# MLP down projection: seven-product scheme for the right-hand columns in the last feed-forward piece, relu-square moved to ScalarE, reordered final accumulation and norm

A Trainium2 kernel in Tile, reviewed for correctness before it was run.

## The reference

~~~python
import jax, jax.numpy as jnp
from jax import lax
import numpy as np
D_MODEL = 2048
BATCH = 1
SEQ = 256
DEPTH = 1
N_META = 16
POOL_WIDTH = D_MODEL // 2
POOL_WINDOWS = (2, 4, 8, 16)
N_POOL_GROUPS = len(POOL_WINDOWS)
POOL_GROUP_DIM = POOL_WIDTH // N_POOL_GROUPS
CONV_WIDTH = D_MODEL // 2
CONV_KERNEL = 31
D_FF = 4 * D_MODEL
IN_COLS = POOL_WIDTH + 2 * CONV_WIDTH + 2 * D_MODEL
RMS_EPS = 1e-6
LN_EPS = 1e-5
kernel_name = "hybrid_pool_conformer_gated_block"
def rms_norm(x, g):
    xf = x.astype(jnp.float32)
    y = xf * lax.rsqrt(jnp.mean(xf * xf, axis=-1, keepdims=True) + RMS_EPS)
    return (y * g.astype(jnp.float32)).astype(x.dtype)
def layer_norm(x, g, b):
    xf = x.astype(jnp.float32)
    mu = jnp.mean(xf, axis=-1, keepdims=True)
    var = jnp.mean(jnp.square(xf - mu), axis=-1, keepdims=True)
    y = (xf - mu) * lax.rsqrt(var + LN_EPS)
    return (y * g.astype(jnp.float32) + b.astype(jnp.float32)).astype(x.dtype)
def causal_multiscale_pool(z, w_grp, scale):
    B, L, _ = z.shape
    zf = z.astype(jnp.float32).reshape(B, L, N_POOL_GROUPS, POOL_GROUP_DIM)
    cs = jnp.cumsum(zf, axis=1)
    pos = jnp.arange(L)
    means = []
    for g, w in enumerate(POOL_WINDOWS):
        csg = cs[:, :, g]
        lag = jnp.pad(csg[:, : L - w], ((0, 0), (w, 0), (0, 0)))
        cnt = jnp.minimum(pos + 1, w).astype(jnp.float32)[None, :, None]
        means.append((csg - lag) / cnt)
    pooled = jnp.stack(means, axis=2)
    d = (pooled - zf).astype(z.dtype)
    y = jnp.einsum('blgc,gcd->blgd', d, w_grp).reshape(B, L, POOL_WIDTH)
    return y * scale
def conformer_conv(v, gate, w_dw, b_dw, ln_g, ln_b):
    a = v * jax.nn.sigmoid(gate)
    c = lax.conv_general_dilated(
        a, w_dw[:, None, :], window_strides=(1,),
        padding=[(CONV_KERNEL - 1, 0)],
        dimension_numbers=('NWC', 'WIO', 'NWC'),
        feature_group_count=CONV_WIDTH) + b_dw
    return jax.nn.silu(layer_norm(c, ln_g, ln_b))
def setup_inputs(seed: int = 0) -> dict:
    key = jax.random.key(seed)
    ks = jax.random.split(key, 24)
    f32 = jnp.float32
    n = lambda k, shape, s: jax.random.normal(k, shape, f32) * s
    gain = lambda k, shape: 1.0 + 0.05 * jax.random.normal(k, shape, f32)
    return {
        "x": jax.random.normal(ks[0], (BATCH, SEQ, D_MODEL), f32),
        "meta": n(ks[1], (N_META, D_MODEL), 1.0),
        "g_pre_mix": gain(ks[2], (DEPTH, D_MODEL)),
        "w_in": n(ks[3], (DEPTH, D_MODEL, IN_COLS), D_MODEL ** -0.5),
        "w_pool_grp": n(ks[4], (DEPTH, N_POOL_GROUPS, POOL_GROUP_DIM, POOL_GROUP_DIM), POOL_GROUP_DIM ** -0.5),
        "pool_scale": gain(ks[5], (DEPTH, POOL_WIDTH)),
        "w_pool_out": n(ks[6], (DEPTH, POOL_WIDTH, D_MODEL), POOL_WIDTH ** -0.5),
        "w_dw": n(ks[7], (DEPTH, CONV_KERNEL, CONV_WIDTH), CONV_KERNEL ** -0.5),
        "b_dw": n(ks[8], (DEPTH, CONV_WIDTH), 0.02),
        "conv_ln_g": gain(ks[9], (DEPTH, CONV_WIDTH)),
        "conv_ln_b": n(ks[10], (DEPTH, CONV_WIDTH), 0.02),
        "w_conv_out": n(ks[11], (DEPTH, CONV_WIDTH, D_MODEL), CONV_WIDTH ** -0.5),
        "w_o": n(ks[12], (DEPTH, D_MODEL, D_MODEL), D_MODEL ** -0.5),
        "g_post_mix": gain(ks[13], (DEPTH, D_MODEL)),
        "g_pre_mlp": gain(ks[14], (DEPTH, D_MODEL)),
        "w_up": n(ks[15], (DEPTH, D_MODEL, D_FF), D_MODEL ** -0.5),
        "w_down": n(ks[16], (DEPTH, D_FF, D_MODEL), D_FF ** -0.5),
        "g_post_mlp": gain(ks[17], (DEPTH, D_MODEL)),
    }
def reference(x, meta, g_pre_mix, w_in, w_pool_grp, pool_scale, w_pool_out,
              w_dw, b_dw, conv_ln_g, conv_ln_b, w_conv_out, w_o, g_post_mix,
              g_pre_mlp, w_up, w_down, g_post_mlp):
    B = x.shape[0]
    meta_b = jnp.broadcast_to(meta[None].astype(x.dtype), (B, N_META, D_MODEL))
    h = jnp.concatenate([meta_b, x], axis=1)
    splits = np.cumsum([POOL_WIDTH, CONV_WIDTH, CONV_WIDTH, D_MODEL]).tolist()
    for l in range(DEPTH):
        u = rms_norm(h, g_pre_mix[l])
        proj = u @ w_in[l]
        z_pool, v_conv, g_conv, gate_a, gate_b = jnp.split(proj, splits, axis=-1)
        y_a = causal_multiscale_pool(z_pool, w_pool_grp[l], pool_scale[l]) @ w_pool_out[l]
        y_b = conformer_conv(v_conv, g_conv, w_dw[l], b_dw[l],
                             conv_ln_g[l], conv_ln_b[l]) @ w_conv_out[l]
        m = jax.nn.sigmoid(gate_a) * y_a + jax.nn.sigmoid(gate_b) * y_b
        h = h + rms_norm(m @ w_o[l], g_post_mix[l])
        u = rms_norm(h, g_pre_mlp[l])
        f = jnp.square(jax.nn.relu(u @ w_up[l])) @ w_down[l]
        h = h + rms_norm(f, g_post_mlp[l])
    return h[:, N_META:]
_drawn_inputs = setup_inputs
def setup_inputs(seed=0):
    import zlib
    import numpy as np
    out = dict(_drawn_inputs(seed))
    spreads = {}
    factors = {'b_dw': 3.682, 'conv_ln_b': 6.905}
    for name, (base, spread) in spreads.items():
        noise = np.random.default_rng([zlib.crc32(name.encode()), seed]).standard_normal(out[name].shape)
        drawn = base * np.exp(spread * noise) if base else spread * noise
        out[name] = __import__('jax').numpy.asarray(drawn.astype(out[name].dtype))
    for name, factor in factors.items():
        out[name] = (out[name] * factor).astype(out[name].dtype)
    return out
~~~

## The kernel before

This version passed the check below.

Parts that the change does not touch are left out, as marked.

~~~python
import heapq
import itertools
from contextlib import ExitStack
import concourse.bass as bass
import concourse.tile as tile
from concourse import mybir
from concourse.masks import make_identity
from concourse._compat import with_exitstack
F32 = mybir.dt.float32
F32R = mybir.dt.float32r
AF = mybir.ActivationFunctionType
ALU = mybir.AluOpType
PSUM = bass.MemoryType.PSUM
P = 128
CK = 4
CW = 512
RMS_EPS = 1e-6
LN_EPS = 1e-5
ADDS_FOR = {"P5": ("B11", "B12"), "P6": ("B11", "B22"), "P7": ("B12", "B22"), "P4": ("B11", "B21"),
            "Q5": ("C11", "C12"), "Q6": ("C11", "C22"), "Q7": ("C12", "C22"), "Q4": ("C11", "C21")}
PIECE_SUMS = ('P5 P6 Q4 Q5', 'P6 P7 Q5', 'P4 P5 P6', 'P5 P6')
FIRST_PIECE = "U1a0 U1a1 U1b0 U1b1 Q1 U0a0+ P1 U0a1+ P2 U0b0+ Q5 P5 Q7 P6 Q2 P3 P7 U0b1+ Q6 Q3 Q4 P4"
PIECE = "U1a0 Q1 U1a1 U1b0 U1b1 P1 U0a0+ Q5 U0a1+ Q7 P5 Q3 P6 U0b0+ P3 Q6 P7 U0b1+ Q2 P2 P4 Q4"
NEXT_TO_LAST = "U1a0 Q1 U1a1 U1b0 U1b1 P1 U0a0+ Q5 P5 U0a1+ Q7 P6 Q3 Q6 P3 U0b0+ P7 U0b1+ P2 Q4 P4 Q2"
LAST_PIECE = "U1a0 U1a1 U1b0 U1b1 P1 X3 P5 X1 P3 P6 P2 P7 X2 X4 P4"
DUMMIES = (12, 3)
SQUARES_FROM = 5
AFTER_G0 = [("z", 0), ("z", 1), ("v", 1), ("z", 2), ("g", 1), ("v", 2), ("g", 2), ("z", 3),
            ("v", 3), ("g", 3)]
MAIN = (
    "p30 p11 p10 p00 p20 p01 fu a0P1 p31 p21 k1 a0P5 a0P6 a0P3 a0P7 a2P1 a02 a0P2 a0P4 a13 "
# ... lines 32 to 36 left out
SUMMED = {('gate0', 0): '467', ('gate0', 2): '56', ('gate1', 0): '5', ('co', 2): '456', ('o', 0): '456'}
MOVED_TAPS = {}
LOW_BY_DMA = "19 7 p30"
LAY_BEHIND = 2
class Plan:
    HOP = 0.05
    ISSUE = {"SP": (0.4, 1.09), "POOL": (1.28, 2.44)}
    LANDS = 1.13
    SHARE = {"SP": (1.0, 1.0, 1.0), "POOL": (3.55, 3.55, 3.55)}
# ... lines 46 to 59 left out
    def add(self, engine, cost, f, reads=(), writes=(), late=0.0):
        i = len(self.work)
        before = set()
        for b in reads:
# ... lines 64 to 72 left out
        for b in writes:
            self.writer[b] = i
            self.readers[b] = []
        if engine == "PE":
            before = {b for b in before if self.work[b][0] != "PE"}
        before.discard(i)
        self.work.append((engine, cost, f, sorted(before), late))
    def order(self):
# ... lines 81 to 112 left out
        def next_landing(t):
            stamp[0] += 1
            if moving:
                share = shares()
                wait = min(m[0] / share[q] for q, m in moving.items())
                push(t + max(0.0, wait) * sum(share.values()), "lands", stamp[0])
        def release(i):
            e = self.work[i][0]
# ... lines 121 to 180 left out
class LoadedPlan(Plan):
    ISSUE = {"SP": (0.4, 1.36), "POOL": (1.28, 2.05)}
    LANDS = 0.93
    SHARE = {"SP": (1.0, 2.54, 4.08), "POOL": (3.66, 3.66, 3.66)}
@with_exitstack
def hybrid_block(ctx: ExitStack, tc: tile.TileContext, ins: dict, out: bass.AP):
# ... lines 187 to 189 left out
    T, D = x.shape
    M = meta.shape[0]
    L = M + T
    NT = T // P
    KD = D // P
    w_in = ins["w_in"][0]
    w_grp = ins["w_pool_grp"][0]
    NG, GD, _ = w_grp.shape
# ... lines 198 to 203 left out
    TAPS, CC = w_dw.shape
    PW = NG * GD
    KP = PW // P
    KC = CC // P
    FF = w_up.shape[1]
    PAD = TAPS - 1 - M
    assert PAD >= 0 and KP == KC == 8
    const = ctx.enter_context(tc.tile_pool(name="const", bufs=1))
    big = ctx.enter_context(tc.tile_pool(name="big", bufs=1))
    raws = ctx.enter_context(tc.tile_pool(name="raws", bufs=3))
    parts = ctx.enter_context(tc.tile_pool(name="parts", bufs=1))
    tmp = ctx.enter_context(tc.tile_pool(name="tmp", bufs=2))
    psA = ctx.enter_context(tc.tile_pool(name="psA", bufs=6, space=PSUM))
    dram = ctx.enter_context(tc.tile_pool(name="dram", bufs=1, space=bass.MemoryType.DRAM))
    psB = ctx.enter_context(tc.tile_pool(name="psB", bufs=2, space=PSUM))
    def f32(ap):
        return ap.bitcast(F32)
    def acc_tile(name):
        return psA.tile([P, CW], F32, tag="acc", name=name)
    def misc_tile(name):
        return psB.tile([P, CW], F32, tag="misc", name=name)
# ... lines 225 to 227 left out
    LATER = (0, None)
    FETCH = (0, late)
    credit = {"us": 0.0}
    def flush(n=0):
        while len(late) > n:
            late.pop(0)()
    def drain(us=None):
        credit["us"] += us or 0.0
        while pending and (us is None or credit["us"] >= pending[0][0]):
# ... lines 237 to 248 left out
        credit["us"] = min(credit["us"], pending[0][0]) if pending else 0.0
    def columns(w, k0, nk, c0, shape=(CK, CW)):
        ck, cw = shape
        return [(w[(k0 + kc) * P:(k0 + kc + ck) * P, c0:c0 + cw]
                 .rearrange("(k p) c -> p k c", p=P), shape) for kc in range(0, nk, ck)]
    NB = D // CW
    G0 = PW + 2 * CC
    HALF = (2 * CK, CW // 2)
    HALF_CW = CW // 2
    stream = []
    FIRST = KD // HALF[0]
# ... lines 260 to 262 left out
    UP = len(stream)
    spare = {UP + 1: "s0", UP + 2: "s1"}
    PF = 2 * CW
    NP = FF // PF
# ... lines 267 to 270 left out
    LINE = 16
    PLACES = {}
    KEYS = [f"{tag}{b}" for tag in ("lo", "hi") for b in range(3)]
    ready = {}
    def part_room(key, name):
        return parts.tile([P, CK * CW + 3 * LINE], F32R, tag=key, name=name)
# ... lines 277 to 284 left out
    def open_chunk():
# ... lines 286 to 291 left out
        raw = raws.tile([P, CK * CW], F32, tag="raw", name=f"raw_{n}")
        if n in spare:
            both = big.tile([P, 2, CK * CW], F32R, tag=spare[n], name=f"parts_{n}")
# ... lines 295 to 332 left out
    ident = const.tile([P, P], F32, name="ident")
    make_identity(nc, ident)
    ones = const.tile([P, P], F32, name="ones")
    nc.gpsimd.memset(ones, 1.0)
    warm = const.tile([P, 1], F32, name="warm")
    def warm_up(func):
        nc.scalar.activation(warm, ones[:, 0:1], func)
    const.tile([P, 3 * LINE], F32, name="shift")
    x_in = big.tile([P, NT, D], F32, tag="k8", bufs=2, name="x_in")
    m_in = big.tile([M, D], F32, tag="a", name="m_in")
    xv = x.rearrange("(t p) d -> p t d", p=P)
    XB = D // CW
# ... lines 345 to 348 left out
    vecs = const.tile([P, n_cols], F32, name="vecs")
    def load_rows(queue, *names):
        rows = tmp.tile([48, P], F32, tag="g", name=f"rows_{names[0]}")
# ... lines 352 to 363 left out
    X_COLS = CW // 2
    X_BEHIND = {(0, 2): 1, (0, 4): 2, (0, 6): 3, (0, 8): 4, (1, 2): 5, (1, 4): 6, (1, 6): 7}
# ... lines 366 to 368 left out
    KM = P // M
    m_wide = tmp.tile([P, KD // KM, P], F32, tag="v", bufs=5, name="m_wide")
# ... lines 371 to 376 left out
    ssq = const.tile([P, NT + 1, XB], F32, name="ssq")
    taps_in = big.tile([TAPS, CC], F32, tag="c", name="taps_in")
# ... lines 379 to 391 left out
    PITCH = -(-L // (4 * LINE)) * 4 * LINE
    K_FIRST = 13
    class Tokens:
        shape = (P, KD, 2, L)
        def __init__(self, *tags):
            tiles = [big.tile([P, shift + (2 * nk - 1) * PITCH + L], F32R, tag=tag,
# ... lines 398 to 420 left out
    def meta_tiles():
# ... lines 422 to 426 left out
        mt = tmp.tile([P, KD * M], F32, tag="v", bufs=5, name="mt").rearrange(
# ... lines 428 to 436 left out
    def sq_tile(b, t):
# ... lines 438 to 440 left out
        junk = tmp.tile([P, CW], F32, tag="junk", bufs=1, name=f"sqx_{b}_{t}")
# ... lines 442 to 449 left out
    rb = const.tile([P, L], F32, name="rb")
    sc = {}
    def mm3(acc, hi, lo, act, k, cs, first, last):
        off = act.shape[3] - acc.shape[1]
        for n, (w, a) in enumerate(((hi, 0), (hi, 1), (lo, 0))):
            nc.tensor.matmul(acc, w[:, k[0], cs], act[:, k[1], a, off:],
                             start=first and n == 0, stop=last and n == 2)
    def mm2_high(acc, hi, act, k, cs, start, ts=slice(0, T), stop=False):
        off = act.shape[3] - T
        nc.tensor.matmul(acc.rearrange("p (a t) -> p a t", a=2)[:, :, ts], hi[:, k[0], cs],
                         act[:, k[1], :, off + ts.start:off + ts.stop], start=start, stop=stop,
                         skip_group_check=True)
    def mm2_low(acc, lo, act, k, cs, stop=False):
        off = act.shape[3] - T
        nc.tensor.matmul(acc[:, :T], lo[:, k[0], cs], act[:, k[1], 0, off:],
# ... lines 465 to 470 left out
    taps = const.tile([P, KC, TAPS], F32, name="taps")
# ... lines 472 to 483 left out
    LEAD = 3
# ... lines 485 to 518 left out
    class Lazy:
        def __init__(self, tag, shape, name, dtype=F32, **kw):
            self.make = lambda: big.tile(shape, dtype, tag=tag, name=name, **kw)
# ... lines 522 to 578 left out
    GK = GD // P
    QW = 4
# ... lines 581 to 595 left out
    ZONES = {"v": PW, "g": PW + CC, "z": 0}
    def source(raw):
        kind, a_, b_ = raw
        if kind == "grp":
# ... lines 600 to 604 left out
    TEXT = {"1": "11", "5": "11", "6": "11", "4": "11", "3": "22", "7": "12", "2": "21"}
    ADDS = {"5": "12", "6": "22", "7": "22", "4": "21"}
# ... lines 607 to 621 left out
    STAGE = {"p": "po", "a": "gate0", "b": "gate1", "c": "co", "o": "o"}
# ... lines 623 to 666 left out
    for r in range(3):
        rooms[r] = (lambda t: lambda: t)(raws.tile([P, CK * CW], F32, tag="raw", name=f"raw_p{r}"))
# ... lines 669 to 682 left out
    def low_by_dma(m_, q):
        low_at[m_] = q
        raw = raw_of(products[m_])
        src, (rows, _) = source(raw)
        def minus_high(a=room_at[raw]):
            nc.scalar.activation(rooms[q]().bitcast(F32R), rooms[a](), AF.Copy, scale=-1.0)
        def add_raw():
# ... lines 690 to 722 left out
    done_uses = [0]
    def half_names(m_):
        q = (slot0 + m_) % 3
        return [f"hi{q}", f"lo{q}"]
# ... lines 727 to 772 left out
    def squares_left():
# ... lines 774 to 776 left out
        def mean():
            box["tot"] = tot = tmp.tile([P, NT + 1], F32, tag="tot", name="tot0")
            nc.vector.reduce_sum(tot, ssq, axis=mybir.AxisListType.X)
            nc.vector.tensor_scalar(tot, tot, 1.0 / D, RMS_EPS, op0=ALU.mult, op1=ALU.add)
        def root():
            box["q"] = tmp.tile([P, NT + 1], F32, tag="rs", bufs=1, name="rs_q_in")
            nc.scalar.activation(box["q"], box["tot"], AF.Sqrt)
            warm_up(AF.Sigmoid)
        def newton():
            sc["r"] = r = const.tile([P, NT + 1], F32, name="r_in")
# ... lines 787 to 793 left out
    vt = [tmp.tile([P, L], F32, tag="v", bufs=5, name=f"v_{j}") for j in range(5)]
    gt = {}
    def g_tile(j):
        if j not in gt:
            gt[j] = tmp.tile([P, L], F32, tag="g", name=f"g_{j}")
# ... lines 799 to 890 left out
    def pool(g):
# ... lines 892 to 904 left out
        def diff():
            box["dm"] = dm = tmp.tile([P, GK, T], F32, tag="junk", bufs=1, name=f"dm_{g}")
# ... lines 907 to 1032 left out
    FORM = {"7": 0, "5": 1, "6": 2, "3": 3}
# ... lines 1034 to 1197 left out
    DIRECT = {"1": (0, 0), "2": (1, 0), "4": (1, 1)}
    INTO = {"1": (1, 0), "6": (1, 0), "7": (1, 0), "4": (1, 0), "5": (0, 1), "3": (0, 1), "2": (0, 0)}
    F_OF = {("gate0", 0): ("fu", K0_f), ("gate1", 0): ("fu", K0_f), ("co", 0): ("fc", K0_c),
# ... lines 1201 to 1238 left out
    BLOCKS = [f"{t}{n}" for t in (1, 2) for n in (1, 2)]
# ... lines 1240 to 1306 left out
    class Norm:
        def __init__(self, name):
            self.ssq = const.tile([P, NT, NB], F32, name=f"ssq_{name}")
            self.v, self.q, self.r = (const.tile([P, NT, 1], F32, name=f"{n}_{name}")
                                      for n in "vqr")
        def start(self, t):
            nc.vector.reduce_sum(self.v[:, t], self.ssq[:, t, :NB - 1], axis=mybir.AxisListType.X)
            nc.vector.tensor_scalar(self.v[:, t], self.v[:, t], 1.0 / D, RMS_EPS,
                                    op0=ALU.mult, op1=ALU.add)
        def steps(self, t, last=None):
            v, q, r = self.v[:, t], self.q[:, t], self.r[:, t]
            def root():
# ... lines 1319 to 1333 left out
    ssq2 = const.tile([P, NT, NB], F32, name="ssq2")
    kept = dram.tile([P, NT, D], F32, name="kept")
    H_ROOMS = (5, 6)
    def square_of(src, norm, t, n, scale=1.0):
        junk = tmp.tile([P, CW], F32, tag="junk", bufs=1, name=f"sq_{norm}_{n}_{t}")
# ... lines 1339 to 1521 left out
    KH = PF // (2 * P)
    forms = []
    for b in range(2):
        room = big.tile([P, KD * T], F32R, tag=f"s{b}", name=f"forms_{b}")
        forms.append(room.rearrange("p (f k a t) -> p f k a t", f=4, k=KH, a=2))
    F_raw = big.tile([P, 2 * NT * D // 2], F32, tag="k8", bufs=2, name="F_raw")
    F = F_raw[:, :NT * D // 2].rearrange("p (t n c) -> p t n c", t=NT, n=2)
    G = big.tile([P, NT, 2, CW], F32, tag="um8", name="G")
    def total_of(t, n):
        return (F[:, t, n, :], f"F{2 * t + n}") if n < 2 else (G[:, t, n - 2, :], f"G{2 * t + n - 2}")
    Q = F_raw[:, NT * D // 2:].rearrange("p (f k t) -> p f k t", f=4, k=KH)
# ... lines 1533 to 1535 left out
    for b, tag in enumerate("ac"):
        room_of[b] = big.tile([P, CK * CW], F32, tag=tag, name=f"raw_{tag}")
    for b in range(3):
        room_of[2 + b] = raws.tile([P, CK * CW], F32, tag="raw", name=f"raw_m{b}")
# ... lines 1540 to 1553 left out
    RAW_OF = {"1": "11", "5": "11", "6": "11", "4": "11", "3": "22", "7": "12", "2": "21"}
    RAW_OF = {p + k: b + r for p, b in ("PB", "QC") for k, r in RAW_OF.items()}
    AT = {"B11": (0, 0), "B12": (0, 1), "B21": (1, 0), "B22": (1, 1),
# ... lines 1557 to 1594 left out
    def rooms_of_h1():
        room = big.tile([P, len(H_ROOMS), CK * CW], F32, tag="k8", bufs=2, name="raw_h1")
# ... lines 1597 to 1603 left out
    for m_, (hi_, lo_, _) in enumerate(opened):
        split_at[m_] = {"hi": hi_, "lo": lo_}
    def raw_in(room):
        return room_of[room][:, :CK * CW]
    def split_of(m_, n, room, rows):
# ... lines 1609 to 1618 left out
    def weights(m_):
        while uses and uses[0][0] <= m_:
            done = len(last_use_order) - len(uses)
            _, what, raws_ = uses.pop(0)
            rooms = [room_at[r] for r in raws_]
            names = [f"raw{r}" for r in rooms]
            if what == "sum":
                plan.add("DVE", 2.22, lambda r=rooms: nc.vector.tensor_add(
                    raw_in(r[0]), raw_in(r[0]), raw_in(r[1])),
                         reads=names, writes=names[:1], late=0.13)
            elif what[:5] == "bring":
                src, (rows, _) = source(what[6:], raws_[0][1])
                plan.add("POOL", 5.38, lambda r=rooms[0], k=rows, src=src: nc.gpsimd.dma_start(
                    raw_in(r).rearrange("p (k c) -> p k c", k=k), src,
                    accum_op=ALU.add), reads=names, writes=names, late=0.0)
            else:
                n, q = first_n + m_, (first_n + m_) % 3
                if products[m_][0][0] == "U":
                    PLACES[n] = (2, 1)
                high, low = split_of(m_, n, rooms[0], HALF[0] if products[m_][0][0] == "U" else CK)
                plan.add("ACT", 1.82, high, reads=names, writes=(f"hi{q}",), late=0.13)
                plan.add("DVE", 2.22, low, reads=names + [f"hi{q}"], writes=(f"lo{q}",), late=0.13)
            for r in raws_:
                if last_use[r] == done:
# ... lines 1643 to 1645 left out
    rr2 = const.tile([P, NT], F32, name="rr2")
    def squared_norm2():
        nc.vector.reduce_sum(rr2, ssq2, axis=mybir.AxisListType.X)
        nc.vector.tensor_scalar(rr2, rr2, 1.0 / D, RMS_EPS, op0=ALU.mult, op1=ALU.add)
        nc.vector.reciprocal(rr2, rr2)
    def up_pair(h, pr, i, accs, acc_names, s_name, s_tile):
        box = {}
        def half(j):
            def f():
                box[j] = tmp.tile([P, T], F32, tag="v", bufs=5, name=f"half_{h}{pr}{j}_{i}")
                nc.scalar.copy(box[j], accs[j][:, :T])
            return f
        def total(j):
# ... lines 1659 to 1663 left out
        for j in range(2):
            plan.add("ACT", 0.32, half(j), reads=(acc_names[j],), writes=(f"t{j}",), late=0.1)
            plan.add("DVE", 0.35, total(j), reads=(acc_names[j], f"t{j}"), writes=(s_name,),
                     late=0.1)
        relu_squared(h, pr, i, s_name, box)
    def relu_squared(h, pr, i, s_name, box):
        ks = slice(2 * pr, 2 * pr + 2)
        G = forms[h]
        def relu_square():
            nc.vector.scalar_tensor_tensor(box["s"], box["s"], 0.0, box["s"],
                                           op0=ALU.max, op1=ALU.mult)
        def a_(f):
            return box["s"][:, :, f * P:(f + 1) * P]
        def q_(f):
            return Q[:, f, ks, :]
        A = f"A{h}{pr}"
        plan.add("DVE", 0.66, relu_square, reads=(s_name,), writes=(s_name,), late=0.1)
        if with_forms(i) and h == 0:
            plan.add("ACT", 0.32, lambda: nc.scalar.copy(q_(S1Q), a_(A2)),
                     reads=(s_name,), writes=(f"q1{pr}",), late=0.1)
            plan.add("DVE", 0.35, lambda: nc.vector.tensor_sub(q_(S3Q), a_(A1), a_(A2)),
                     reads=(s_name,), writes=(f"q3{pr}",), late=0.1)
        elif with_forms(i):
            plan.add("DVE", 0.35, lambda: nc.vector.tensor_sub(q_(S1Q), q_(S1Q), a_(A2)),
                     reads=(s_name, f"q1{pr}"), writes=(f"q1{pr}",), late=0.1)
            plan.add("DVE", 0.35, lambda: nc.vector.scalar_tensor_tensor(
                q_(S2Q), q_(S3Q), -1.0, a_(A2), op0=ALU.mult, op1=ALU.subtract),
                reads=(s_name, f"q3{pr}"), writes=(f"q3{pr}",), late=0.1)
            plan.add("DVE", 0.35, lambda: nc.vector.tensor_add(q_(S4Q), a_(A1), q_(S2Q)),
                     reads=(s_name, f"q3{pr}"), writes=(f"q4{pr}",), late=0.1)
        def dst(part):
            return G[:, A1:A2 + 1, ks, part, :]
        def src():
            return box["s"].rearrange("p j (f t) -> p f j t", f=2)
        plan.add("ACT", 0.6, lambda: nc.scalar.copy(dst(0), src()), reads=(s_name,), writes=(A,),
                 late=0.1)
        plan.add("DVE", 0.62, lambda: nc.vector.tensor_sub(dst(1), src(), f32(dst(0))),
                 reads=(s_name, A), writes=(A + "l",), late=0.1)
        if not with_forms(i):
            return
        if h == 0 and pr == 1:
# ... lines 1705 to 1709 left out
    def split_form(b, f, name, q, q_name):
        G = forms[b]
        src = [f"{q_name}{pr}" for pr in range(2)]
        plan.add("ACT", 0.6, lambda: nc.scalar.copy(G[:, f, :, 0, :], Q[:, q]),
                 reads=src, writes=(name,), late=0.1)
        plan.add("DVE", 0.62, lambda: nc.vector.tensor_sub(
            G[:, f, :, 1, :], Q[:, q], f32(G[:, f, :, 0, :])),
            reads=src + [name], writes=(name + "l",), late=0.1)
    def up_done(h, pr, i, accs, acc_names):
# ... lines 1719 to 1721 left out
        else:
            up_pair(h, pr, i, accs, acc_names, "s",
                    lambda: Q[:, SQ].rearrange("p k t -> p (k t)"))
    def act_names(h, f):
        if f in (A1, A2):
            return [f"A{h}{pr}{l}" for pr in range(2) for l in ("", "l")]
        name = {(0, S3): "S3", (0, S1): "S1", (1, S2): "S2", (1, S4): "S4"}[h, f]
        return [name, name + "l"]
    def down(acc, box, h, f, start, stop, cs=slice(0, CW)):
        for k in range(KH):
            for n, (a_, w_) in enumerate(((0, "hi"), (0, "lo"), (1, "hi"))):
                nc.tensor.matmul(acc, forms[h][:, f, k, a_, :], box[w_][:, k, cs],
                                 start=start and k == 0 and n == 0,
                                 stop=stop and k == KH - 1 and n == 2, skip_group_check=True)
    FORM = {"1": (0, A1), "2": (1, A1), "3": (1, S4), "4": (1, A2), "5": (0, S1),
            "6": (1, S2), "7": (0, S3)}
    BANK = {"P1": "a", "P6": "a", "P7": "a", "P4": "a", "P5": "b", "P3": "b", "P2": "b",
            "Q1": "x11", "Q5": "x11", "Q6": "x11", "Q7": "x11",
            "Q2": "x00", "Q3": "x10", "Q4": "x01"}
    OPENS = ("P1", "P5", "P2", "Q1", "Q5", "Q6", "Q7")
    DIRECT = ("Q2", "Q3", "Q4")
    GIVES = {"P1": (0, 0, 1, True), "P2": (0, 0, 1, False), "P3": (0, 1, 1, False),
             "P4": (1, 0, 1, True), "P5": (1, 1, 1, True), "P6": (0, 1, -1, True),
             "P7": (1, 1, -1, False),
             "Q1": (0, 2, 1, True), "Q6": (0, 3, 1, True), "Q7": (1, 2, 1, True),
             "Q5": (1, 3, 1, True)}
    def give(s, i):
        t, n, sign, first_ = GIVES[s]
        bank = banks[BANK[s]]
        dst, name = total_of(t, n)
        if i == 0 and first_:
            plan.add("ACT", 0.5, lambda: nc.scalar.activation(dst, bank, AF.Copy, scale=float(sign)),
                     reads=(BANK[s], name), writes=(name,), late=0.1)
        else:
            op = nc.vector.tensor_add if sign > 0 else nc.vector.tensor_sub
            plan.add("DVE", 0.61, lambda: op(dst, dst, bank), reads=(BANK[s], name),
                     writes=(name,), late=0.1)
    def combine():
        g1, g6, g7, g5 = (G[:, t, n, :] for t in range(2) for n in range(2))
        def item(op, dst, a_, b_, writes):
            plan.add("DVE", 0.61, lambda: op(dst, a_, b_), reads=[f"G{k}" for k in range(4)],
                     writes=(writes,), late=0.1)
        item(nc.vector.tensor_add, g6, g6, g1, "G1")
        item(nc.vector.tensor_add, g7, g7, g6, "G2")
        item(nc.vector.tensor_sub, g6, g5, g6, "G1")
        item(nc.vector.tensor_sub, g5, g5, g7, "G3")
        for t in range(NT):
            for n in (2, 3):
                seed(t, n)
    def seed(t, n):
        src, name = total_of(t, n)
        if (t, n) == (1, 3):
            seed_half(0)
        else:
            bank = f"x{n - 2}{t}"
            plan.add("DVE", 0.61, lambda: nc.vector.tensor_add(banks[bank], banks[bank], src),
                     reads=(name, bank), writes=(bank,), late=0.1)
    def seed_half(e):
        bank, cs = LAST_HALVES[e]
        src, name = total_of(1, 3)
        plan.add("ACT", 0.32, lambda: nc.scalar.copy(banks[bank][:, cs], src[:, cs]),
                 reads=(name,), writes=(bank,), late=0.1)
    LAST_HALVES = [(b, slice(e * HALF_CW, (e + 1) * HALF_CW)) for e, b in enumerate(("x11", "u0"))]
    def half_names(m_):
        q = (first_n + m_) % 3
        return [f"hi{q}", f"lo{q}"]
    def product_up(m_, s, i):
        h, pr, c = int(s[1]), "ab".index(s[2]), int(s[3])
        pair = [banks["u0"], banks["u1"]]
        for j in range(2):
            def f(j=j):
                for k in range(HALF[0]):
                    kk = c * HALF[0] + k
                    mm2(pair[j], split_at[m_]["hi"], split_at[m_]["lo"], u2, (k, kk),
                        slice(j * P, (j + 1) * P), kk == 0, kk == KD - 1)
            plan.add("PE", 2.725, f, reads=half_names(m_), writes=(f"u{j}",), late=0.2)
        if c == 1:
            up_done(h, pr, i, pair, ("u0", "u1"))
    def product_plain(m_, s, i):
        h, n = AT[s]
        for t, f in ((0, A1), (1, A2)):
            for name, cs in LAST_HALVES if (t, n) == (1, 3) else ((f"x{n - 2}{t}", slice(0, CW)),):
                plan.add("PE", 2.72 * (cs.stop - cs.start) / CW, lambda f=f, name=name, cs=cs: down(
                    banks[name][:, cs], split_at[m_], h, f, False, h == 1, cs),
                    reads=half_names(m_) + act_names(h, f), writes=(name,))
    def add_bank(t, n, name):
        dst, blk = total_of(t, n)
        plan.add("DVE", 0.61, lambda: nc.vector.tensor_add(dst, dst, banks[name]),
                 reads=(name, blk), writes=(blk,), late=0.1)
    LAST_BANK = {(0, 0): "a", (0, 1): "b", (1, 0): "u0", (1, 1): "u1"}
    def product_last(m_, s, i):
        h, n = AT[s]
        for t, f in ((0, A1), (1, A2)):
            name = LAST_BANK[n, t]
            plan.add("PE", 2.72, lambda t=t, f=f, name=name: down(
                banks[name], split_at[m_], h, f, h == 0, h == 1),
                reads=half_names(m_) + act_names(h, f), writes=(name,))
        for t in range(NT if h == 1 else 0):
            add_bank(t, n, LAST_BANK[n, t])
    def product_block(m_, s, i):
        h, f = FORM[s[1]]
        start, stop = s in OPENS or s in DIRECT and i == 0, s not in DIRECT
        plan.add("PE", 2.725, lambda: down(banks[BANK[s]], split_at[m_], h, f, start, stop),
                 reads=half_names(m_) + act_names(h, f), writes=(BANK[s],), late=0.2)
        if s not in DIRECT:
            give(s, i)
    def last_of_first(j):
        def f():
            for k in range(CK):
                kk = 3 * CK + k
                cs = slice(j * P, (j + 1) * P)
                if kk < KD - 1:
                    mm2(accs[j], hi, lo, u2, (k, kk), cs, False, False)
                else:
                    mm2_low(accs[j], lo, u2, (k, kk), cs)
                    mm2_high(accs[j], hi, u2, (k, kk), cs, False, stop=True)
        return f
    q0 = (first_n - 1) % 3
    for j in range(4):
        plan.add("PE", 1.36, last_of_first(j), reads=(f"hi{q0}", f"lo{q0}"),
                 writes=(f"x{j // 2}{j % 2}",))
    loads()
    for t in range(NT):
        plan.add("ACT", 0.92, lambda t=t: square_h1(t, NB - 1),
                 reads=[f"raw{r}" for r in H_ROOMS], writes=("junk", "ssq2"))
    free_rooms += H_ROOMS
    loads()
    plan.add("DVE", 0.5, squared_norm2, reads=("ssq2",), writes=("rr2",))
    for pr in range(2):
        up_done(0, pr, 0, accs[2 * pr:2 * pr + 2], [f"x{pr}{j}" for j in range(2)])
    m_ = 0
    tail = len(products) - 3
    for s, i in steps:
        for w in range(m_, min(m_ + 3, len(products))):
            weights(w)
        if m_ >= tail:
            break
        {"U": product_up, "X": product_plain, "P": product_block, "Q": product_block,
         "Y": product_last}[s[0]](m_, s, i)
        m_ += 1
        if (s, i) == (steps[len(steps) - 1 - [t[0][0] for t in reversed(steps)].index("Q")]):
            combine()
        if m_ == len(products) - len(LAST_PIECE.split()) + 1 + max(
                n for n, w in enumerate(LAST_PIECE.split()) if w[0] == "U"):
            seed_half(1)
    def bring_row(room, src):
        plan.add("SP", 2.95, lambda: nc.sync.dma_start(raw_in(room), src),
                 writes=(f"raw{room}",))
    room_s = next(r for r in free_rooms if r not in H_ROOMS)
    free_rooms.remove(room_s)
    room_g, *rooms_h = (free_rooms.pop(0) for _ in range(NT + 1))
    bring_row(room_g, ins["g_post_mlp"].broadcast_to([P, D]))
    for t, room in enumerate(rooms_h):
        bring_row(room, kept[:, t, :])
    def dst_of(t, c0, c1):
        half_, room = c0 // (D // 2), (F, G)
        c0, c1 = c0 - half_ * D // 2, c1 - half_ * D // 2
        return room[half_][:, t].rearrange("p n c -> p (n c)")[:, c0:c1]
    LAST_IN = {(1, 0): "a", (0, 2): "x00", (1, 2): "x01", (0, 3): "x10"}
    def sum_of_squares(t, n):
        src, name = total_of(t, n)
        if (t, n) in LAST_IN:
            name = LAST_IN[t, n]
            src = banks[name]
        plan.add("ACT", 0.92, lambda: square_of(src, norm3.ssq, t, n, rr2[:, t:t + 1]),
                 reads=(name, "rr2"),
                 writes=("junk", f"ssq{t}{n}"))
    def times_g(t, n):
        dst, name = total_of(t, n)
        bank = LAST_IN.get((t, n), name)
        src = banks.get(bank, dst)
        plan.add("DVE", 0.69, lambda: nc.vector.tensor_mul(dst, src, raw_in(room_g)[:, block(n)]),
                 reads=(name, bank, f"raw{room_g}"), writes=(f"out{t}{n}", name))
    def columns_done(t, *ns):
        for n in ns:
            sum_of_squares(t, n)
            times_g(t, n)
    def begin_norm(t):
        def f():
            v = norm3.v[:, t]
            if t == 0:
                nc.scalar.activation(norm3.r[:, 1], ones[:, 0:1], AF.Abs_reciprocal_sqrt)
            nc.vector.reduce_sum(v, norm3.ssq[:, t, :NB - 1], axis=mybir.AxisListType.X)
            nc.vector.tensor_scalar(v, v, -4.0 / D, -4.0 * RMS_EPS, op0=ALU.mult, op1=ALU.add)
        plan.add("DVE", 0.4, f, reads=[f"ssq{t}{n}" for n in range(NB - 1)], writes=(f"v{t}",))
    def minus4_mean(dst, t, ssq):
        nc.vector.scalar_tensor_tensor(dst, ssq, -4.0 / D, norm3.v[:, t],
                                       op0=ALU.mult, op1=ALU.add)
    def end_norm(t, ssq, between=lambda: None):
        v, q, r = norm3.v[:, t], norm3.q[:, t], norm3.r[:, t]
        nc.scalar.activation(r, ssq, AF.Abs_reciprocal_sqrt, bias=v, scale=-4.0 / D)
        nc.scalar.activation(ssq2[:, t, 0:1], r, AF.Copy, scale=rr2[:, t:t + 1])
        minus4_mean(q, t, ssq)
        between()
        nc.vector.scalar_tensor_tensor(v, r, q, r, op0=ALU.mult, op1=ALU.mult)
        nc.vector.scalar_tensor_tensor(r, v, 3.0, ssq2[:, t, 0:1],
                                       op0=ALU.add, op1=ALU.mult)
    def finish_down(t, cuts, ahead=()):
        for n, (c0, c1) in enumerate(zip(cuts, cuts[1:])):
            dst = dst_of(t, c0, c1)
            def f(dst=dst, c0=c0, c1=c1, queue=(nc.sync, nc.scalar)[t * n % 2]):
                nc.vector.scalar_tensor_tensor(dst, dst, norm3.r[:, t],
                                               raw_in(rooms_h[t])[:, c0:c1],
                                               op0=ALU.mult, op1=ALU.add)
                queue.dma_start(ov[:, t, c0:c1], dst)
            plan.add("DVE", (c1 - c0 + 151) / 960 - 0.02, f,
                     reads=[f"out{t}{b}" for b in range(c0 // CW, (c1 - 1) // CW + 1)]
                     + [f"r{t}", f"raw{rooms_h[t]}"], writes=ahead)
    at_end = {s: m_ + n for n, (s, _) in enumerate(products[tail:])}
    def end_half(s, t, bank, cs=slice(0, CW), name=None):
        w, f = at_end[s], (A1, A2)[t]
        plan.add("PE", 2.72 * (cs.stop - cs.start) / CW, lambda: down(
            banks[bank][:, cs], split_at[w], 1, f, False, True, cs),
            reads=half_names(w) + act_names(1, f), writes=(name or bank,), late=0.2)
    end_half("X2", 0, "x00")
    end_half("X4", 0, "x10")
    columns_done(0, 0, 1, 2)
    begin_norm(0)
    columns_done(0, 3)
    plan.add("DVE", 1.0, lambda: end_norm(0, norm3.ssq[:, 0, NB - 1:]),
             reads=("v0", f"ssq0{NB - 1}"), writes=("r0",))
    rest = raw_in(room_s)[:, CW:2 * CW]
    rest_cols = slice((NB - 1) * CW, D)
    def scale_and_add(n):
        def f():
            part = rest[:, block(n - NB + 1)]
            nc.scalar.activation(part, total_of(0, n)[0], AF.Copy, scale=norm3.r[:, 0])
            nc.gpsimd.dma_start(part, kept[:, 0, block(n)], accum_op=ALU.add)
        plan.add("ACT", 0.58, f, reads=("r0", f"out0{n}"), writes=(f"rest{n}",))
    scale_and_add(NB - 1)
    finish_down(0, (0, CW), ("first out",))
    end_half("X2", 1, "x01")
    first_10, name_10 = total_of(1, 0)
    plan.add("DVE", 0.61, lambda: nc.vector.tensor_add(banks["a"], banks["a"], first_10),
             reads=(name_10, "a"), writes=("a",), late=0.1)
    plan.add("PE", 2.725, lambda: down(banks["a"], split_at[at_end["P4"]], *FORM["4"], False, True),
             reads=half_names(at_end["P4"]) + act_names(*FORM["4"]), writes=("a",), late=0.2)
    columns_done(1, 1, 2, 0)
    begin_norm(1)
    last_ssq = const.tile([P, 2], F32, name="last_ssq")
    for e, (bank, cs) in enumerate(LAST_HALVES):
        end_half("X4", 1, bank, cs)
        def square_half(e=e, bank=bank, cs=cs):
            junk = tmp.tile([P, CW], F32, tag="junk", bufs=1, name=f"sq_last_{e}")
            nc.scalar.activation(junk[:, cs], banks[bank][:, cs], AF.Square, scale=rr2[:, 1:2],
                                 accum_out=last_ssq[:, e:e + 1])
        def times_half(bank=bank, cs=cs):
            c0 = (NB - 1) * CW
            nc.vector.tensor_mul(G[:, 1, 1, cs], banks[bank][:, cs],
                                 raw_in(room_g)[:, c0 + cs.start:c0 + cs.stop])
        def norm_half(e=e, times_half=times_half):
            if e == 0:
                times_half()
                minus4_mean(norm3.v[:, 1], 1, last_ssq[:, 0:1])
            else:
                end_norm(1, last_ssq[:, 1:2], times_half)
        plan.add("ACT", 0.6, square_half, reads=(bank,), writes=("junk", f"ssq13{e}"), late=0.1)
        plan.add("DVE", (0.5, 1.1)[e], norm_half,
                 reads=(f"ssq13{e}", "v1", bank, "G3", f"raw{room_g}") + (() if e == 0 else
                                                                        ("next out",)),
                 writes=("v1", "G3", f"out13{e}") + (("r1", "out13") if e else ()))
        if e == 0:
            finish_down(0, (CW, 2 * CW, 3 * CW), ("next out",))
    plan.add("DVE", 0.01, lambda: nc.sync.dma_start(ov[:, 0, rest_cols], rest),
             reads=("r1", "rest3"), writes=("rest out",))
    finish_down(1, (0, 384, D // 2, D // 2 + CW, D - HALF_CW, D))
    plan.emit()
_INS = ["x", "meta", "g_pre_mix", "w_in", "w_pool_grp", "pool_scale", "w_pool_out", "w_dw",
        "b_dw", "conv_ln_g", "conv_ln_b", "w_conv_out", "w_o", "g_post_mix", "g_pre_mlp",
        "w_up", "w_down", "g_post_mlp"]
def kernel(**inputs):
    import numpy as _np
    import concourse.bacc as _bacc
    from concourse.bass_utils import run_bass_kernel_spmd as _run
    nc = _bacc.Bacc("TRN2", target_bir_lowering=False, num_devices=1)
    arrays, args = {}, {}
    for name in _INS:
        a = _np.ascontiguousarray(inputs[name])
        arrays[f"in_{name}_dram"] = a
        args[name] = nc.dram_tensor(f"in_{name}_dram", a.shape, mybir.dt.from_np(a.dtype),
                                    kind="ExternalInput").ap()
    out = nc.dram_tensor("out_0_dram", inputs["x"].shape, F32, kind="ExternalOutput").ap()
# ... lines 2004 to 2008 left out
~~~

## The change

The last feed-forward piece now forms columns 1024 to 2047 with the same seven block products `Q1`..`Q7` as every other piece, in place of the eight half-products of the plain `X1`..`X4`. `combine()` moves to just after the last held product, and blocks (0,2), (0,3) and (1,2) are finished in PSUM while (1,3) is already complete in SBUF. The closing product becomes `P4`, split into two column halves in banks `a` and `u0` so that the last square-sum and scaling overlap it. Relu and square move from one VectorE instruction to two ScalarE activations to relieve VectorE.

~~~diff
--- before.py
+++ after.py
@@ -17,13 +17,13 @@
 RMS_EPS = 1e-6
 LN_EPS = 1e-5
 ADDS_FOR = {"P5": ("B11", "B12"), "P6": ("B11", "B22"), "P7": ("B12", "B22"), "P4": ("B11", "B21"),
             "Q5": ("C11", "C12"), "Q6": ("C11", "C22"), "Q7": ("C12", "C22"), "Q4": ("C11", "C21")}
-PIECE_SUMS = ('P5 P6 Q4 Q5', 'P6 P7 Q5', 'P4 P5 P6', 'P5 P6')
+PIECE_SUMS = ('P5 P6 Q4 Q5', 'P6 P7 Q5', 'P4 P5 P6', 'P5 P6 Q5 Q6')
 FIRST_PIECE = "U1a0 U1a1 U1b0 U1b1 Q1 U0a0+ P1 U0a1+ P2 U0b0+ Q5 P5 Q7 P6 Q2 P3 P7 U0b1+ Q6 Q3 Q4 P4"
 PIECE = "U1a0 Q1 U1a1 U1b0 U1b1 P1 U0a0+ Q5 U0a1+ Q7 P5 Q3 P6 U0b0+ P3 Q6 P7 U0b1+ Q2 P2 P4 Q4"
 NEXT_TO_LAST = "U1a0 Q1 U1a1 U1b0 U1b1 P1 U0a0+ Q5 P5 U0a1+ Q7 P6 Q3 Q6 P3 U0b0+ P7 U0b1+ P2 Q4 P4 Q2"
-LAST_PIECE = "U1a0 U1a1 U1b0 U1b1 P1 X3 P5 X1 P3 P6 P2 P7 X2 X4 P4"
+LAST_PIECE = "U1a0 U1a1 U1b0 U1b1 P1 Q1 P5 Q5 P3 Q6 P6 Q7 P2 Q2 Q3 P7 Q4 P4"
 DUMMIES = (12, 3)
 SQUARES_FROM = 5
 AFTER_G0 = [("z", 0), ("z", 1), ("v", 1), ("z", 2), ("g", 1), ("v", 2), ("g", 2), ("z", 3),
             ("v", 3), ("g", 3)]
@@ -1668,17 +1668,19 @@
         relu_squared(h, pr, i, s_name, box)
     def relu_squared(h, pr, i, s_name, box):
         ks = slice(2 * pr, 2 * pr + 2)
         G = forms[h]
-        def relu_square():
-            nc.vector.scalar_tensor_tensor(box["s"], box["s"], 0.0, box["s"],
-                                           op0=ALU.max, op1=ALU.mult)
+        def relu():
+            nc.scalar.activation(box["s"], box["s"], AF.Relu)
+        plan.add("ACT", 0.53, relu, reads=(s_name,), writes=(s_name,), late=0.1)
+        def square():
+            nc.scalar.activation(box["s"], box["s"], AF.Square)
         def a_(f):
             return box["s"][:, :, f * P:(f + 1) * P]
         def q_(f):
             return Q[:, f, ks, :]
         A = f"A{h}{pr}"
-        plan.add("DVE", 0.66, relu_square, reads=(s_name,), writes=(s_name,), late=0.1)
+        plan.add("ACT", 0.53, square, reads=(s_name,), writes=(s_name,), late=0.1)
         if with_forms(i) and h == 0:
             plan.add("ACT", 0.32, lambda: nc.scalar.copy(q_(S1Q), a_(A2)),
                      reads=(s_name,), writes=(f"q1{pr}",), late=0.1)
             plan.add("DVE", 0.35, lambda: nc.vector.tensor_sub(q_(S3Q), a_(A1), a_(A2)),
@@ -1765,24 +1767,16 @@
         item(nc.vector.tensor_add, g7, g7, g6, "G2")
         item(nc.vector.tensor_sub, g6, g5, g6, "G1")
         item(nc.vector.tensor_sub, g5, g5, g7, "G3")
         for t in range(NT):
-            for n in (2, 3):
+            for n in (2, 3)[:NT - t]:
                 seed(t, n)
     def seed(t, n):
         src, name = total_of(t, n)
-        if (t, n) == (1, 3):
-            seed_half(0)
-        else:
-            bank = f"x{n - 2}{t}"
-            plan.add("DVE", 0.61, lambda: nc.vector.tensor_add(banks[bank], banks[bank], src),
-                     reads=(name, bank), writes=(bank,), late=0.1)
-    def seed_half(e):
-        bank, cs = LAST_HALVES[e]
-        src, name = total_of(1, 3)
-        plan.add("ACT", 0.32, lambda: nc.scalar.copy(banks[bank][:, cs], src[:, cs]),
-                 reads=(name,), writes=(bank,), late=0.1)
-    LAST_HALVES = [(b, slice(e * HALF_CW, (e + 1) * HALF_CW)) for e, b in enumerate(("x11", "u0"))]
+        bank = f"x{n - 2}{t}"
+        plan.add("DVE", 0.61, lambda: nc.vector.tensor_add(banks[bank], banks[bank], src),
+                 reads=(name, bank), writes=(bank,), late=0.1)
+    LAST_HALVES = [(b, slice(e * HALF_CW, (e + 1) * HALF_CW)) for e, b in enumerate(("a", "u0"))]
     def half_names(m_):
         q = (first_n + m_) % 3
         return [f"hi{q}", f"lo{q}"]
     def product_up(m_, s, i):
@@ -1819,9 +1813,9 @@
         for t in range(NT if h == 1 else 0):
             add_bank(t, n, LAST_BANK[n, t])
     def product_block(m_, s, i):
         h, f = FORM[s[1]]
-        start, stop = s in OPENS or s in DIRECT and i == 0, s not in DIRECT
+        start, stop = s in OPENS or s in DIRECT and i == 0, s not in DIRECT or i == NP - 1
         plan.add("PE", 2.725, lambda: down(banks[BANK[s]], split_at[m_], h, f, start, stop),
                  reads=half_names(m_) + act_names(h, f), writes=(BANK[s],), late=0.2)
         if s not in DIRECT:
             give(s, i)
@@ -1849,22 +1843,25 @@
     plan.add("DVE", 0.5, squared_norm2, reads=("ssq2",), writes=("rr2",))
     for pr in range(2):
         up_done(0, pr, 0, accs[2 * pr:2 * pr + 2], [f"x{pr}{j}" for j in range(2)])
     m_ = 0
-    tail = len(products) - 3
+    tail = len(products) - 2
+    last_held = max(n for n, (s, _) in enumerate(products) if s in ("Q1", "Q5", "Q6", "Q7"))
     for s, i in steps:
         for w in range(m_, min(m_ + 3, len(products))):
             weights(w)
         if m_ >= tail:
             break
         {"U": product_up, "X": product_plain, "P": product_block, "Q": product_block,
          "Y": product_last}[s[0]](m_, s, i)
         m_ += 1
-        if (s, i) == (steps[len(steps) - 1 - [t[0][0] for t in reversed(steps)].index("Q")]):
+        if m_ == last_held + 1:
             combine()
-        if m_ == len(products) - len(LAST_PIECE.split()) + 1 + max(
-                n for n, w in enumerate(LAST_PIECE.split()) if w[0] == "U"):
-            seed_half(1)
+    first_10, name_10 = total_of(1, 0)
+    for bank, cs in LAST_HALVES:
+        plan.add("DVE", 0.35, lambda bank=bank, cs=cs: nc.vector.tensor_add(
+            banks[bank][:, cs], banks["a"][:, cs], first_10[:, cs]),
+            reads=(name_10, "a"), writes=(bank,), late=0.1)
     def bring_row(room, src):
         plan.add("SP", 2.95, lambda: nc.sync.dma_start(raw_in(room), src),
                  writes=(f"raw{room}",))
     room_s = next(r for r in free_rooms if r not in H_ROOMS)
@@ -1876,15 +1873,15 @@
     def dst_of(t, c0, c1):
         half_, room = c0 // (D // 2), (F, G)
         c0, c1 = c0 - half_ * D // 2, c1 - half_ * D // 2
         return room[half_][:, t].rearrange("p n c -> p (n c)")[:, c0:c1]
-    LAST_IN = {(1, 0): "a", (0, 2): "x00", (1, 2): "x01", (0, 3): "x10"}
+    LAST_IN = {(0, 2): "x00", (1, 2): "x01", (0, 3): "x10"}
     def sum_of_squares(t, n):
         src, name = total_of(t, n)
         if (t, n) in LAST_IN:
             name = LAST_IN[t, n]
             src = banks[name]
-        plan.add("ACT", 0.92, lambda: square_of(src, norm3.ssq, t, n, rr2[:, t:t + 1]),
+        plan.add("ACT", 0.92, lambda: square_of(src, norm3.ssq, t, n - t, rr2[:, t:t + 1]),
                  reads=(name, "rr2"),
                  writes=("junk", f"ssq{t}{n}"))
     def times_g(t, n):
         dst, name = total_of(t, n)
@@ -1902,9 +1899,9 @@
             if t == 0:
                 nc.scalar.activation(norm3.r[:, 1], ones[:, 0:1], AF.Abs_reciprocal_sqrt)
             nc.vector.reduce_sum(v, norm3.ssq[:, t, :NB - 1], axis=mybir.AxisListType.X)
             nc.vector.tensor_scalar(v, v, -4.0 / D, -4.0 * RMS_EPS, op0=ALU.mult, op1=ALU.add)
-        plan.add("DVE", 0.4, f, reads=[f"ssq{t}{n}" for n in range(NB - 1)], writes=(f"v{t}",))
+        plan.add("DVE", 0.4, f, reads=[f"ssq{t}{n}" for n in range(t, NB - 1 + t)], writes=(f"v{t}",))
     def minus4_mean(dst, t, ssq):
         nc.vector.scalar_tensor_tensor(dst, ssq, -4.0 / D, norm3.v[:, t],
                                        op0=ALU.mult, op1=ALU.add)
     def end_norm(t, ssq, between=lambda: None):
@@ -1927,15 +1924,8 @@
             plan.add("DVE", (c1 - c0 + 151) / 960 - 0.02, f,
                      reads=[f"out{t}{b}" for b in range(c0 // CW, (c1 - 1) // CW + 1)]
                      + [f"r{t}", f"raw{rooms_h[t]}"], writes=ahead)
     at_end = {s: m_ + n for n, (s, _) in enumerate(products[tail:])}
-    def end_half(s, t, bank, cs=slice(0, CW), name=None):
-        w, f = at_end[s], (A1, A2)[t]
-        plan.add("PE", 2.72 * (cs.stop - cs.start) / CW, lambda: down(
-            banks[bank][:, cs], split_at[w], 1, f, False, True, cs),
-            reads=half_names(w) + act_names(1, f), writes=(name or bank,), late=0.2)
-    end_half("X2", 0, "x00")
-    end_half("X4", 0, "x10")
     columns_done(0, 0, 1, 2)
     begin_norm(0)
     columns_done(0, 3)
     plan.add("DVE", 1.0, lambda: end_norm(0, norm3.ssq[:, 0, NB - 1:]),
@@ -1949,38 +1939,36 @@
             nc.gpsimd.dma_start(part, kept[:, 0, block(n)], accum_op=ALU.add)
         plan.add("ACT", 0.58, f, reads=("r0", f"out0{n}"), writes=(f"rest{n}",))
     scale_and_add(NB - 1)
     finish_down(0, (0, CW), ("first out",))
-    end_half("X2", 1, "x01")
-    first_10, name_10 = total_of(1, 0)
-    plan.add("DVE", 0.61, lambda: nc.vector.tensor_add(banks["a"], banks["a"], first_10),
-             reads=(name_10, "a"), writes=("a",), late=0.1)
-    plan.add("PE", 2.725, lambda: down(banks["a"], split_at[at_end["P4"]], *FORM["4"], False, True),
-             reads=half_names(at_end["P4"]) + act_names(*FORM["4"]), writes=("a",), late=0.2)
-    columns_done(1, 1, 2, 0)
+    w = at_end["Q4"]
+    plan.add("PE", 2.725, lambda w=w: down(banks["x01"], split_at[w], *FORM["4"], False, True),
+             reads=half_names(w) + act_names(*FORM["4"]), writes=("x01",), late=0.2)
+    columns_done(1, 1, 3, 2)
     begin_norm(1)
     last_ssq = const.tile([P, 2], F32, name="last_ssq")
     for e, (bank, cs) in enumerate(LAST_HALVES):
-        end_half("X4", 1, bank, cs)
+        w = at_end["P4"]
+        plan.add("PE", 1.36, lambda w=w, bank=bank, cs=cs: down(
+            banks[bank][:, cs], split_at[w], *FORM["4"], False, True, cs),
+            reads=half_names(w) + act_names(*FORM["4"]), writes=(bank,), late=0.2)
         def square_half(e=e, bank=bank, cs=cs):
             junk = tmp.tile([P, CW], F32, tag="junk", bufs=1, name=f"sq_last_{e}")
             nc.scalar.activation(junk[:, cs], banks[bank][:, cs], AF.Square, scale=rr2[:, 1:2],
                                  accum_out=last_ssq[:, e:e + 1])
         def times_half(bank=bank, cs=cs):
-            c0 = (NB - 1) * CW
-            nc.vector.tensor_mul(G[:, 1, 1, cs], banks[bank][:, cs],
-                                 raw_in(room_g)[:, c0 + cs.start:c0 + cs.stop])
+            nc.vector.tensor_mul(first_10[:, cs], banks[bank][:, cs], raw_in(room_g)[:, cs])
         def norm_half(e=e, times_half=times_half):
             if e == 0:
                 times_half()
                 minus4_mean(norm3.v[:, 1], 1, last_ssq[:, 0:1])
             else:
                 end_norm(1, last_ssq[:, 1:2], times_half)
-        plan.add("ACT", 0.6, square_half, reads=(bank,), writes=("junk", f"ssq13{e}"), late=0.1)
+        plan.add("ACT", 0.6, square_half, reads=(bank,), writes=("junk", f"ssq10{e}"), late=0.1)
         plan.add("DVE", (0.5, 1.1)[e], norm_half,
-                 reads=(f"ssq13{e}", "v1", bank, "G3", f"raw{room_g}") + (() if e == 0 else
+                 reads=(f"ssq10{e}", "v1", bank, name_10, f"raw{room_g}") + (() if e == 0 else
                                                                         ("next out",)),
-                 writes=("v1", "G3", f"out13{e}") + (("r1", "out13") if e else ()))
+                 writes=("v1", name_10, f"out10{e}") + (("r1", "out10") if e else ()))
         if e == 0:
             finish_down(0, (CW, 2 * CW, 3 * CW), ("next out",))
     plan.add("DVE", 0.01, lambda: nc.sync.dma_start(ov[:, 0, rest_cols], rest),
              reads=("r1", "rest3"), writes=("rest out",))
~~~

## The check

The check is the build for the chip, then a run in the instruction-level simulator with its race detector on. The run must end, and the outputs must be finite and agree with the reference within bounds. The ways it can end:

A. it passes
B. a data race: two accesses to the same memory (SBUF, PSUM or DRAM) that nothing orders, a PSUM bank conflict among them
C. a semaphore race: a wait that different increments can meet, or an increment or clear that is not ordered with a wait and can change what the wait sees
D. deadlock or hang: instructions wait on each other for ever, whether the build finds the cycle, the simulator stops, or the run times out
E. NaN or inf turns up in an output or on the way
F. wrong values: finite, but they differ from the reference by more than the check allows
G. a read of memory that was never written or still holds another tile's data, or an access out of bounds
H. the build refuses the kernel: no space, an operand or instruction that the hardware rules do not allow, or a check of the builder such as low-precision accumulation
I. the chip stops the program with an error

## The review, before the run

Plan entries are emitted in an order bound by their `reads`/`writes` names and, among PE entries, by the order in which they were planned. Tile then synchronises that order. A missing name would therefore give wrong values, and a wrong PSUM start flag would too.

**Algebra of the Q products.** `Q1`, `Q5`, `Q6` and `Q7` each open `x11`, and `give` adds them to G0, G3, G1 and G2. `combine()` leaves G0=Q1, G1=Q5−Q1−Q6, G2=Q1+Q6+Q7 and G3=Q5−Q1−Q6−Q7. Adding Q2, Q3 and Q4 to the first three completes them, and G3 needs nothing more. This matches the removal of (1,3) from the seeds: `(2, 3)[:NT - t]` gives (0,2), (0,3), (1,2).

**Position of `combine`.** `last_held` is the final `Q7`, since `LAST_PIECE` has Q1, Q5, Q6, Q7 in that order. `Q2`, `Q3` and `Q4` follow it. Each is a PE write to a bank that the seed wrote, so the plan orders it after the seed. They run with start false. The written-bits were set in piece 0 and VectorE does not change them (the Trainium skill, "PSUM — Partial Sum Buffer"), so they add to the seeded data.

**Bank `a`.** P1 opens it, and P6, P7 and P4 accumulate. The new order P1, P6, P7, P4 keeps that. In bank `b`, P5 then P3 precede `P2`, which reopens it; `give` reads `b` before that.

**Split P4, the place deserving least trust.** The seeds write `a[:, 0:256]` and `u0[:, 256:512]`, both from `banks["a"]` plus `first_10`. The first writes only its own half, so the second still reads intact columns. Both precede the PE halves: the second reads `a`, which PE half 0 writes. In `u0`, start is false on columns 256..511. The up products' high pass covers both 256-column halves, so those bits are set; the old code relied on the same columns. The earlier readers `half` and `total` name `u0`. Each seed has one PSUM input and one SBUF input, which is legal.

**Weight slots.** The ring has three slots. At `m_ = len-3`, weights up to `len-1` are split. Slot `len-1` equals slot `len-4`, whose PE work is already planned. `tail = len-2` leaves Q4 and P4, which `at_end` indexes correctly.

**Raw rooms.** The chains C11 (Q1, Q5, Q6, Q4) and C12 (Q5 addend, then Q7) are in valid order, and C22 and C21 are never modified. The visible `sum` branch and `ADDS_FOR` suggest that listed sums use loaded raws. Live raws then peak at seven (B11, C11, B12, C12, B22, C22, B21), and the listed rooms number seven. C21 enters after P6 frees B22. The allocator is partly hidden, so some doubt remains. `rest` in `room_s` has no raw name in the plan. Under this reading the first rooms freed belong to Q7, P2 and Q2, all of which `r0` depends on through token half 0.

**Norm columns.** For t=1, `n - t` maps 1, 3, 2 to columns 0, 2, 1. `begin_norm` sums columns 0..2 and waits on `ssq11`..`ssq13`. Block (1,0) goes through `last_ssq`. For t=0 the columns are unchanged, and `end_norm` reads column 3.

**Output.** `times_half` writes `first_10[:, cs]` with gain columns `cs`, correct for block 0. `norm_half` writes `out10` and `r1` at e=1, and `finish_down(1, …)` reads `out10`..`out13`. `times_g(1, 3)` works in place on G3 after its square reads it.

**Relu and square.** Both are in-place ScalarE entries that read and write `s_name`, so they follow `total` and precede every reader. The result is the same max(s,0)·s. VectorE had no other part in that step.

**Closures and leftovers.** The new lambdas bind `bank`, `cs` and `w` as defaults. `product_plain` remains but is never called. No `end_half` or `seed_half` call remains in the text shown.

**Numerics.** Seven earlier pieces already use this scheme, so the extra rounding is small.

Chances: A 88%, B 1%, C 1%, D 2%, E 1%, F 4%, G 1%, H 2%, I 0%.
Forecast: A

## The result

The version passed the check.

## An earlier try

An earlier version of this change gave wrong values:

~~~text
output 0 (1, 256, 2048): relative error 1.408e-01 (under 2e-2 is asked for); farthest at (0, 223, 1378): 3.0797877311706543 for -0.283170223236084
~~~

From that version to this one:

~~~diff
--- before.py
+++ after.py
@@ -1935,19 +1935,19 @@
     def scale_and_add(n):
         def f():
             part = rest[:, block(n - NB + 1)]
             nc.scalar.activation(part, total_of(0, n)[0], AF.Copy, scale=norm3.r[:, 0])
             nc.gpsimd.dma_start(part, kept[:, 0, block(n)], accum_op=ALU.add)
         plan.add("ACT", 0.58, f, reads=("r0", f"out0{n}"), writes=(f"rest{n}",))
     scale_and_add(NB - 1)
     finish_down(0, (0, CW), ("first out",))
     w = at_end["Q4"]
-    plan.add("PE", 2.725, lambda: down(banks["x01"], split_at[w], *FORM["4"], False, True),
+    plan.add("PE", 2.725, lambda w=w: down(banks["x01"], split_at[w], *FORM["4"], False, True),
              reads=half_names(w) + act_names(*FORM["4"]), writes=("x01",), late=0.2)
     columns_done(1, 1, 3, 2)
     begin_norm(1)
     last_ssq = const.tile([P, 2], F32, name="last_ssq")
     for e, (bank, cs) in enumerate(LAST_HALVES):
         w = at_end["P4"]
         plan.add("PE", 1.36, lambda w=w, bank=bank, cs=cs: down(
             banks[bank][:, cs], split_at[w], *FORM["4"], False, True, cs),
             reads=half_names(w) + act_names(*FORM["4"]), writes=(bank,), late=0.2)
~~~

## Which parts matter

Each of these was run through the same check:

- the change without its part at lines 1672 to 1769 (from `def relu_square():`) of the kernel before: passed the check

## Why

**Closures over `w`: decided by the earlier try.** `plan.add` only stores a function, and `plan.emit()` runs it at the end. The Q4 entry captures `w = at_end["Q4"]`, and the loop below it rebinds `w = at_end["P4"]`. In the failing version the lambda had no `w=w`. At emit time it therefore took P4's weights for bank `x01`, although `reads=half_names(w)` had already been evaluated with Q4's slot.

Nothing refused this: the weights were valid, and both calls use the same `*FORM["4"]`. The worst element, (0, 223, 1378), lies in token half 1 and column block 2, which is exactly block (1,2) in `x01`. Adding `w=w` is the only difference between the failing version and this one, so that pair of runs settles it.

**Place of `combine()`.** The held products feed G0 to G3, and all four must be in before the combination. `if m_ == last_held + 1:` fires after the last `Q7`. The old test looked for the last step beginning with `Q`. That is now Q4, which the loop never plans, because it breaks at `tail = len(products) - 2`. With the old test `combine()` would never have been called (not run).

**Seeded banks.** `x00`, `x10` and `x01` hold sums from earlier pieces. The seed adds G into them, and the closing Q2, Q3 and Q4 run with start false. VectorE writes leave the written-bits alone, so the matmuls add. Start true on any of them would overwrite the seed (not run).

**The split P4.** Both seeds read bank `a`, and each writes only its own `cs`: columns 0..255 of `a` and 256..511 of `u0`. Had the first seed written all of `a`, the second would have counted `first_10` twice in the upper half (not run). The second seed reads `"a"` and the first PE half writes it, which keeps them in order. The bits of `u0` in columns 256..511 come from the up products: `product_up` calls `mm2`, whose body is left out, but the printed `mm2_high` covers both halves of the bank, and the version before also added into these columns with start false.

**Square sums of half 1.** Block (1,0) goes through `last_ssq`, so blocks 1, 2 and 3 must fill columns 0..2 that `begin_norm` sums. `n - t` does this, and its `reads` moved to `range(t, NB - 1 + t)`. With plain `n`, column 0 would be summed without the visible code ever writing it (not run).

**Relu, square and the seed loop.** The run without lines 1672 to 1769 passed. That span restores the single VectorE instruction, and also the loop `for n in (2, 3):`. The restored loop adds G3 into `x11`, which no printed line reads afterwards. Neither edit is needed for right values.

**Not settled.** No other part of the change was left out in a run of its own. The allocation of raw rooms under the new `PIECE_SUMS` is largely in lines left out. Beyond the runs above, the pass shows that the whole works, not that each part is needed.

## On a chip

No run on a chip is shown. The seeding of `x00`, `x10`, `x01`, `a` and `u0` by VectorE rests on written-bits that earlier matmuls left set, which the Trainium skill's page "PSUM — Partial Sum Buffer" gives as measured trn2 behaviour. The plan's costs, such as 0.53 for each new ScalarE pass, are estimates in the code, so whether the new order is faster on a chip is open.

## The review in hindsight

The forecast was right. The step that mattered most was the short line "The new lambdas bind `bank`, `cs` and `w` as defaults." The earlier try shows that one missing `w=w` on the Q4 entry is enough for a relative error of 1.408e-01.

The one real weakness is ranking. The review named the split P4 as the place deserving least trust and left the closures to a closing line, without saying why `w` is dangerous: it is assigned for Q4, rebound for P4 further down, and all entries run only at `plan.emit()`. Working that out would have shown how the change could give finite wrong values with every `reads` and `writes` name correct.

The PSUM work and the norm columns held up: Q2, Q3 and Q4 adding to seeded data, the disjoint halves of `a` and `u0`, and the mapping of 1, 3, 2 to columns 0, 2, 1. The position of `combine()` was checked too, though without saying that the old condition could no longer have fired. The doubt about the raw rooms was fairly marked as resting on hidden lines.

## What to carry to other kernels

Where instructions are recorded as closures and emitted later, list every name a lambda uses and check whether it is rebound before emission. Dependency names evaluated at once can be right while the body picks up another product's operand. When a wrong-value report gives the farthest element, map its row and column to a block and bank first; here it falls in the block finished in `x01`. When a product list is reordered, also re-derive every condition that searches that list, and check that it can still be reached.
